# A change to a kernel

A Trainium2 kernel in raw Bass. Each change is traced through the code before it is run; then its result is given, and at the end why.

## The inputs

From the reference program:

~~~python
D_MODEL = 1024
BATCH = 1
SEQ = 1024
DEPTH = 1
ROPE_THETA = 500000.0
NORM_EPS = 1e-6
NEG_BIG = -1e30
MLA_HEADS = 8
MLA_NOPE_DIM = 64
MLA_ROPE_DIM = 32
MLA_V_DIM = 64
MLA_Q_RANK = 384
MLA_KV_RANK = 256
MLA_WIDTH = MLA_HEADS * MLA_V_DIM
Q_BLOCK = 128
DIL_HEADS = 8
DIL_HEAD_DIM = 64
DIL_WIDTH = DIL_HEADS * DIL_HEAD_DIM
DIL_ROT_DIM = DIL_HEAD_DIM // 4
DIL_BRANCHES = ((128, 1), (512, 4), (2048, 16))
MIX_WIDTH = MLA_WIDTH + DIL_WIDTH
IN_COLS = MLA_Q_RANK + MLA_KV_RANK + MLA_ROPE_DIM + 3 * DIL_WIDTH
N_EXPERTS = 16
EXPERT_FF = 1024
EC_CAPACITY_FACTOR = 2
N_MOD = 6
DEPTH_2 = 2
CTX_LEN = 256
GRID_W = 64
HEAD_DIM = 64
MIX_W = D_MODEL
A_HEADS = D_MODEL // (4 * HEAD_DIM)
A_DK = HEAD_DIM // 2
A_DV = HEAD_DIM
A_W = A_HEADS * HEAD_DIM
B_HEADS = 3 * D_MODEL // (8 * HEAD_DIM)
B_KV_HEADS = 2
B_W = B_HEADS * HEAD_DIM
B_KV_W = B_KV_HEADS * HEAD_DIM
C_HEADS = 3 * D_MODEL // (8 * HEAD_DIM)
C_W = C_HEADS * HEAD_DIM
WIN_H = 8
WIN_W = 16
EPS = 1e-6
def setup_inputs(seed=0):
    out = dict(first_inputs(seed))
    for name, value in second_inputs(seed + 1).items():
        if name != "x":
            out[name + "_2"] = value
    return out
def setup_inputs(seed=0):
    import zlib
    import numpy as np
    out = dict(_drawn_inputs(seed))
    spreads = {}
    factors = {'b_ada': 4.596,
     'g_mix': 8.0,
     'g_q': 8.0,
     'w_uq': 3.533,
     'g_kv': 8.0,
     'g_ffn': 5.449,
     'b_router': 8.0,
     'ctx_2': 3.383,
     'norm_g_2': 7.988,
     'b_ada_2': 8.0,
     'diff_q_norm_2': 8.0,
     'diff_k_norm_2': 8.0,
     'lambda_q1_2': 8.0,
     'lambda_k1_2': 8.0,
     'lambda_q2_2': 8.0,
     'lambda_k2_2': 8.0,
     'diff_subln_2': 8.0,
     'gqa_q_norm_2': 8.0,
     'gqa_k_norm_2': 8.0,
     'nat_q_norm_2': 8.0,
     'nat_k_norm_2': 8.0,
     'nat_rpb_2': 8.0}
    for name, (base, spread) in spreads.items():
        noise = np.random.default_rng([zlib.crc32(name.encode()), seed]).standard_normal(out[name].shape)
        drawn = base * np.exp(spread * noise) if base else spread * noise
        out[name] = jnp.asarray(drawn.astype(out[name].dtype))
    for name, factor in factors.items():
        out[name] = (out[name] * factor).astype(out[name].dtype)
    return out
~~~

## The kernel

This version passes the check below. Parts that the changes do not touch are left out, as marked.

~~~python
import itertools
import math
from contextlib import ExitStack
import concourse.bass as bass
import numpy as np
from concourse import mybir
F32 = mybir.dt.float32
F32R = mybir.dt.float32r
I32 = mybir.dt.int32
U32 = mybir.dt.uint32
ALU = mybir.AluOpType
ACT = mybir.ActivationFunctionType
AX = mybir.AxisListType
P = 128
D = 1024
KC = D // P
S = 1024
ST = S // P
CTX = 256
# ... lines 20 to 40 left out
GRID = 64
ROWS = S // GRID
# ... lines 43 to 50 left out
TC = P // ROWS
# ... lines 52 to 56 left out
def shape_constants():
# ... lines 58 to 61 left out
    row, col = (t % ROWS).astype(f), (t // ROWS).astype(f)
# ... lines 63 to 74 left out
    ci, r = np.arange(P)[:, None, None] // ROWS, np.arange(P)[:, None, None] % ROWS
    cj, kr = np.arange(3 * TC)[None, :, None], np.arange(ROWS)[None, None, :]
    r0 = np.clip(r - WH // 2, 0, ROWS - WH)
# ... lines 78 to 82 left out
def bias_layout(rpb):
    ci, r = np.arange(P)[:, None, None] // ROWS, np.arange(P)[:, None, None] % ROWS
    cj, kr = np.arange(3 * TC)[None, :, None], np.arange(ROWS)[None, None, :]
# ... lines 86 to 92 left out
def _build(nc, a, k, out, ctx):
# ... lines 94 to 96 left out
    def sem(name):
        sems.append(nc.alloc_semaphore(name))
        return sems[-1]
# ... lines 100 to 103 left out
    def keep(name, shape, dt=F32):
        return ctx.enter_context(nc.sbuf_tensor(name, shape, dt))
# ... lines 106 to 126 left out
    x_sb, x_part = twins(ctx, "x_sb", [P, ST * D])
# ... lines 128 to 136 left out
    h2_d = dram("h2_d", (S, D))
# ... lines 138 to 141 left out
    x_d, ctx_d = dram("x_d", (S, D)), dram("ctx_d", (CTX, D))
# ... lines 143 to 153 left out
    def mod_bias(first, count):
        for row, c0, c1 in [(a["b_ada"], 0, MOD1 // MN)] + [
                (a["b_ada_2"][l:l + 1, :], (MOD1 + l * MOD2) // MN, (MOD1 + (l + 1) * MOD2) // MN) for l in range(L2)]:
            lo, hi = max(c0, first), min(c1, first + count)
            if lo < hi:
                yield lo - first, hi - lo, row[:, (lo - c0) * MN:(hi - c0) * MN]
# ... lines 160 to 185 left out
    def stage_modulation():
# ... lines 187 to 192 left out
        with nc.sbuf_tensor("mod_cin", [P, KC, 3], F32) as c_in, \
# ... lines 194 to 220 left out
            def _(act):
                act.wait_ge(zeros, 1)
                mod_load_bias(act, b_sb, chunks[0], n, biases)
                act.dma_start(x_sb[:, :].rearrange("p (t d) -> p t d", d=D),
# ... lines 225 to 230 left out
                for t in range(ST):
                    scalar.activation(sqr[:, :], x_sb[:, t * D:(t + 1) * D], ACT.Square, accum_out=squares[:, t:t + 1])
# ... lines 233 to 261 left out
    def stage_norm(name, sources, g_row, hT, copies=(), ahead=None):
        kept = sem(f"{name}_kept")
        load, gcol, sq_in, sq_out = sem(f"{name}_ld"), sem(f"{name}_g"), sem(f"{name}_var"), sem(f"{name}_root")
        xn_full = sem(f"{name}_xn")
        t_full, a_free, v_free = sem(f"{name}_t"), sem(f"{name}_afree"), sem(f"{name}_vfree")
        n_src = len(sources)
        with nc.sbuf_tensor(f"{name}_cols", [P, 3 * n_src, KC], F32) as cols, \
# ... lines 269 to 275 left out
            def _(sp):
# ... lines 277 to 283 left out
                for dst, src in copies:
                    sp.dma_start(dst.rearrange("(t p) d -> p t d", p=P), src[:, :].rearrange("p (t d) -> p t d", d=D))\
                        .then_inc(kept, 16)
                sp.wait_ge(load, 48 * n_src)
                if copies:
                    sp.wait_ge(kept, 16 * len(copies))
            @block.scalar
            def _(act):
# ... lines 292 to 295 left out
                for i, (_, tiles, *_) in enumerate(sources):
                    if i == 0:
                        act.wait_ge(gcol, 1)
                    for t in range(tiles):
                        act.wait_ge(t_full, at + 1)
                        for c in range(KC // 2, KC):
                            scalar.activation(hT[:, c, at * P:(at + 1) * P], ps[:, at % 2, c, :], ACT.Identity,
# ... lines 303 to 306 left out
            def _(dve):
# ... lines 308 to 315 left out
                def scaled(at):
                    i, src, t = tiles_of[at]
                    if at >= 2:
                        dve.wait_ge(t_full, at - 1)
                    vector.tensor_scalar(xn[:, at % 2, :], src[:, t * D:(t + 1) * D], r[:, at:at + 1], None, ALU.mult)
                    dve.drain().then_inc(xn_full, 1)
                def modulated(at):
                    i = tiles_of[at][0]
                    dve.wait_ge(t_full, at + 1)
                    for c in range(KC // 2):
                        vector.tensor_scalar(hT[:, c, at * P:(at + 1) * P], ps[:, at % 2, c, :],
# ... lines 327 to 335 left out
            def _(pe):
                for at in range(total):
# ... lines 338 to 343 left out
                    mm.then_inc(t_full, 1)
# ... lines 345 to 352 left out
    def stage_product(name, hT, hT_part, nt, w, N, dst, ring):
# ... lines 354 to 359 left out
        store = [sem(f"{name}_st{j}") for j in range(2)]
        half = nt // 2
        wv = w.rearrange("(k p) n -> p k n", p=P)
        dv = dst.rearrange("(t p) n -> p t n", p=P)
        with ExitStack() as st_:
# ... lines 365 to 393 left out
            def _(act):
                def features(t):
                    tok = slice(t * P, (t + 1) * P)
                    scalar.activation(hH[:, :, tok].bitcast(F32R), hT[:, :, tok], ACT.Copy)
                    act.drain().then_inc(h_high, 1)
                def weights_high(n, i):
                    c0, c1 = pieces[i]
                    if i == 0:
                        act.wait_ge(w_in[n % 2], 16 * (n // 2 + 1))
                    scalar.activation(wH[:, n % 2, c0:c1, :].bitcast(F32R), w_sb[:, n % 2, c0:c1, :], ACT.Copy)
# ... lines 404 to 419 left out
            def _(dve):
                for t in range(nt):
                    tok = slice(t * P, (t + 1) * P)
                    dve.wait_ge(h_high, t + 1)
                    vector.tensor_tensor(hT_part[:, :, tok].bitcast(F32R), hT[:, :, tok], hH[:, :, tok], ALU.subtract)
                    dve.drain().then_inc(h_low, 1)
                    if t == 0:
                        for i, (c0, c1) in enumerate(pieces):
                            dve.wait_ge(w_high, i + 1)
                            vector.tensor_tensor(w_part[:, 0, c0:c1, :].bitcast(F32R), w_sb[:, 0, c0:c1, :],
                                                 wH[:, 0, c0:c1, :], ALU.subtract)
# ... lines 431 to 439 left out
            def _(pool):
                for n in range(tiles):
                    if n + 1 < tiles:
                        for i, (c0, c1) in enumerate(pieces):
                            w_ = (slice(None), (n + 1) % 2, slice(c0, c1), slice(None))
                            pool.wait_ge(w_high, (n + 1) * NP_ + i + 1)
                            pool.tensor_tensor(w_part[w_].bitcast(F32R), w_sb[w_], wH[w_], ALU.subtract).then_inc(w_low, 1)
                    pool.wait_ge(act_out, (n + 1) * half)
                    pool.wait_ge(dve_out, (n + 1) * half)
# ... lines 449 to 502 left out
    def stage_heads1():
# ... lines 504 to 516 left out
        with ExitStack() as st_:
            sb = lambda nm, shape: st_.enter_context(nc.sbuf_tensor(f"{n}_{nm}", shape, F32))
# ... lines 519 to 565 left out
            def _(dve):
                h = ROPE // 2
                def tables(t):
                    return [rot1[:, t, m:m + 1, c0:c1] for c0, c1 in ((0, 16), (16, NF)) for m in range(2)]
# ... lines 570 to 590 left out
                def heads(t):
# ... lines 592 to 596 left out
                    for b in range(2):
# ... lines 598 to 600 left out
                        for m, (half, w) in enumerate(((0, cosm), (1, sinm), (0, sinm), (1, cosm))):
                            vector.tensor_tensor(tmp[m][:, hs, :], qv[:, :, NOPE + half * h:NOPE + (half + 1) * h],
# ... lines 603 to 621 left out
            def _(act):
# ... lines 623 to 649 left out
                def finished(t):
                    if t >= 2:
                        act.wait_ge(t_st[t % 2], 128 * (t // 2))
                    for u, (m, c0, c1) in enumerate(UNITS):
                        act.wait_ge(tr, t * NU + (u + 1))
                        scale = (qscale, 1.0, 64 ** -0.5, 1.0)[m]
                        scalar.activation(outT[m][:, t % 2, LOW, c0:c1, :], tps[:, u % 2, 0:c1 - c0, :], ACT.Copy, scale=scale)
# ... lines 657 to 674 left out
            def _(pe):
# ... lines 676 to 680 left out
                def finished(t):
# ... lines 682 to 686 left out
                    for u, (m, c0, c1) in enumerate(UNITS):
                        if t * NU + u >= 2:
                            pe.wait_ge(ev, t * NU + u - 1)
                        for c in range(c0, c1):
                            mm = tensor.transpose(tps[:, u % 2, c - c0, :], srcs[m][:, c * P:(c + 1) * P], ident[:, :])
# ... lines 692 to 716 left out
            @block.gpsimd
            def _(pool):
                for t in range(ST):
                    for m in range(4):
                        pool.wait_ge(high, t * 4 + m + 1)
                        o = outT[m][:, t % 2]
                        pool.tensor_tensor(o[:, LOW].bitcast(F32R), o[:, LOW], o[:, HIGH], ALU.subtract).then_inc(low, 1)
    def stage_attention(name, loops, pp, addr, dq, sk, tiles, add_bias=None, extra=None,
                        aside=None, prepare=None, apart=False):
        nq, nt_k, dv = len(tiles), sk // P, 64
        steps = [(p, t, j) for p in range(pp) for t in range(nq) for j in range(2)]
        n, M = len(steps), len(steps) // 2
        RING = 4
        ld = [sem(f"{name}_ld{b}") for b in range(2)]
        ex0, tr0 = sem(f"{name}_ex0"), sem(f"{name}_tr0")
        sc, mx, ex, tr, eva, evd, pv, oc, ft, od = (
            sem(f"{name}_{s}") for s in ("sc", "mx", "ex", "tr", "eva", "evd", "pv", "oc", "ft", "od"))
        st = [sem(f"{name}_st{b}") for b in range(2)]
        stored = [sem(f"{name}_ok{b}") for b in range(2)]
        pv_credit = nq + 1
        wide = dq > 64
        stack = {32: [((HIGH, LOW, HIGH, LOW), (HIGH, HIGH, LOW, LOW))] * 2,
                 64: [((HIGH, LOW), (HIGH, HIGH))] * 2}.get(dq)
        count = [sum(b - a_ for a_, b in r) for r in tiles]
        spans = [[(0, r[0][1] - r[0][0]), (512, 512 + r[1][1] - r[1][0])] if apart and len(r) == 2 else
                 [(0, min(w, 512)), (512, w)] if w > 512 else [(0, w)] for r, w in zip(tiles, count)]
        widest = max(s[-1][1] for s in spans)
# ... lines 744 to 753 stand in the diff
        def parts_before(g):
            return sum(by_dve(t) is not None for _, t, _ in steps[:g])
        def starts(t):
            return (0, 512) if apart else itertools.accumulate([0] + [b - a_ for a_, b in tiles[t][:-1]])
        def pieces(t):
            for at, (a_, b) in zip(starts(t), tiles[t]):
                while a_ < b:
                    m = min(b - a_, 512 - at % 512)
                    yield at, a_, m
                    at, a_ = at + m, a_ + m
        def chunks(t):
            return [(at + i * P, c) for at, (a_, b) in zip(starts(t), tiles[t]) for i, c in enumerate(range(a_ // P, b // P))]
        def operands(b, q_, k_):
            if wide:
                for x in (HIGH, LOW):
                    yield qT[0:dq, x, b], q_[x]
                    for j in range(2):
                        yield kT[0:dq, x, b, j], k_[x][j]
                return
            for j in range(2):
                for m, (qx, kx) in enumerate(zip(*stack[j])):
                    rows = slice(m * dq, (m + 1) * dq)
                    yield qT[rows, 0, b, j], q_[qx][:, j, :]
                    yield kT[rows, 0, b, j], k_[kx][j]
                if dq == 64:
                    for m in range(2):
# ... lines 780 to 795 left out
        with ExitStack() as st_:
            sb = lambda nm, shape: st_.enter_context(nc.sbuf_tensor(f"{name}_{nm}", shape, F32))
# ... lines 798 to 801 left out
            prob, pT = sb("prob", [P, SB, widest]), sb("pT", [P, 2, 2, widest])
            nm = sb("nm", [P, SB])
            den, rd = sb("den", [P, RING, 2, 2]), sb("rd", [P, 2])
            oT, o = sb("oT", [P, P]), sb("o", [P, 2, nq, 2 * dv])
            ps = [st_.enter_context(nc.psum_tensor(f"{name}_ps{b}", [P, banks * 512], F32)) for b in range(SB)]
# ... lines 807 to 810 left out
            if extra is not None:
                extra_ready = sem(f"{name}_extra")
            if aside is not None:
                aside_done = sem(f"{name}_aside")
            @block.sync
            def _(sp):
                if extra is not None:
                    extra(sp, extra_ready)
                def body(it):
                    for p in range(pp):
                        b = p % 2
                        q_, k_, v_, _ = addr(it, p)
                        sp.wait_ge(pv, it * M + (p * nq + 1))
                        for dst, src in operands(b, q_, k_):
                            sp.dma_start(dst, src).then_inc(ld[b], 16)
                        for m, vj in enumerate(v_):
                            sp.dma_start(v[:, b, :, m * dv:(m + 1) * dv], vj.rearrange("(t p) d -> p t d", p=P)).then_inc(ld[b], 16)
                iterate(sp, body)
                if aside is not None:
                    sp.wait_ge(aside_done, 16 * aside(sp, aside_done))
            @block.tensor
            def _(pe):
                credit(pe, pv, pv_credit)
                def body(it):
                    def scores(h):
                        p, t, j = steps[h]
                        if t == 0 and j == 0:
# ... lines 838 to 845 stand in the diff
                                                   start=i == 0, stop=i == len(ab) - 1)
                        mm.then_inc(sc, 1)
                    def transposes(h):
# ... lines 849 to 855 stand in the diff
                                mm.then_inc(tr0, 1)
                        if by_dve(t):
                            mm.then_inc(tr, 1)
                    def values(m, second):
                        p, t, _ = steps[2 * m]
                        ch = chunks(t)
                        half = -(-len(ch) // 2)
                        if not second:
                            pe.wait_ge(eva, it * n + (2 * m + 2))
                            pe.wait_ge(evd, it * n + (2 * m + 2))
                        for c in range(half, len(ch)) if second else range(half):
                            for j in range(2):
                                at, key = ch[c]
                                mm = tensor.matmul(po[j * dv:(j + 1) * dv, 0:P], v[:, p % 2, key, j * dv:(j + 1) * dv],
                                                   pT[:, m % 2, j, at:at + P], start=c == 0, stop=c == len(ch) - 1)
                        if second:
                            mm.then_inc(pv, 1)
                    def turned(m):
                        pe.wait_ge(oc, it * M + (m + 1))
                        if m:
                            pe.wait_ge(od, it * M + m)
                        tensor.transpose(pf[:, 0:P], oT[:, :], ident[:, :]).then_inc(ft, 1)
                    for h in range(n + 4 + LAG):
                        g = h - LAG
                        if h < n:
                            scores(h)
                        if 0 <= g < n:
                            transposes(g)
                        if g % 2 == 0 and g >= 4:
                            turned((g - 4) // 2)
                        if g % 2 == 0 and 2 <= g < n + 2:
                            values((g - 2) // 2, False)
                        if g % 2 and 3 <= g < n + 3:
                            values((g - 3) // 2, True)
                iterate(pe, body)
            @block.vector
            def _(dve):
                if extra is not None:
                    dve.wait_ge(extra_ready, 16)
                if prepare is not None:
                    prepare(dve)
                def body(it):
                    def turned_part(g):
                        if 0 <= g < n:
                            p, t, j = steps[g]
                            if by_dve(t):
                                dve.wait_ge(tr, it * parts_before(n) + parts_before(g + 1))
                                cols = slice(*by_dve(t))
                                vector.tensor_copy(pT[:, g // 2 % 2, j, cols], ps[g % SB][:, cols])
                                dve.drain()
                            credit(dve, evd, 1)
                    for h in range(n + 4 + LAG):
                        g = h - LAG
# ... lines 909 to 915 stand in the diff
                            dve.drain()
                            if t == 0:
                                dve.wait_ge(stored[p % 2], turn(it, p))
                            dve.wait_ge(ft, it * M + (m + 1))
                            for j in range(2):
                                s = slice(j * dv, (j + 1) * dv)
                                vector.tensor_scalar(o[:, p % 2, t, s], pf[:, s], rd[:, j:j + 1], None, ALU.mult)
                            dve.drain().then_inc(od, 1)
                        if h < n:
                            p, t, j = steps[h]
                            dve.wait_ge(sc, it * n + (h + 1))
                            most = nm[:, h % SB:h % SB + 1]
                            if add_bias is not None:
                                pause(dve, ticks)
                                add_bias(dve, ps[h % SB], most, p, j, t)
                            else:
                                vector.tensor_reduce(most, ps[h % SB][:, 0:count[t]], AX.X, ALU.max, negate=True)
                            dve.drain().then_inc(mx, 1)
                        turned_part(g)
                iterate(dve, body)
            @block.scalar
            def _(act):
                def body(it):
                    for h in range(n + 3 + LAG):
                        g = h - LAG
                        if g % 2 == 0 and g >= 4:
                            m = (g - 4) // 2
                            act.wait_ge(pv, it * M + (m + 1 + pv_credit))
                            if m:
                                act.wait_ge(ft, it * M + m)
                            scalar.activation(oT[:, :], po[:, 0:P], ACT.Copy)
                            act.drain().then_inc(oc, 1)
                        if 0 <= g < n:
                            p, t, j = steps[g]
                            act.wait_ge(tr0, it * n + (g + 1))
                            cols = slice(*by_act(t))
                            scalar.activation(pT[:, g // 2 % 2, j, cols], ps[g % SB][:, cols], ACT.Copy)
                            act.drain().then_inc(eva, 1)
                        if h < n:
                            p, t, j = steps[h]
                            m = h // 2
                            act.wait_ge(mx, it * n + (h + 1))
# ... lines 958 to 965 stand in the diff
                                                      accum_out=den[:, m % RING, x, j:j + 1])
                                act.drain().then_inc((ex0, ex)[x], 1)
                iterate(act, body)
            @block.gpsimd
            def _(pool):
                for b in range(2):
                    credit(pool, stored[b], 1)
                def body(it):
                    for p in range(pp):
                        b = p % 2
                        pool.wait_ge(od, it * M + (p + 1) * nq)
                        pool.dma_start(addr(it, p)[3].rearrange("(t p) d -> p t d", p=P), o[:, b]).then_inc(st[b], 16)
                        pool.wait_ge(st[b], turn(it, p) * 16)
                        credit(pool, stored[b], 1)
                iterate(pool, body)
    def stage_out(name, w_sb, w_part, nt, load_tile, make_y, gates, targets, n_loads, setup=None, n_setup=0,
                  setup_dve=None, setup_act=None, on_act=None, bufs=None, store=None, squared=False):
        gl, y_full, t_full, y_high, y_low, w_high, w_low, mm_done, out_done = (
            sem(f"{name}_{s}") for s in ("gl", "y", "t", "yhigh", "ylow", "whigh", "wlow", "mm", "out"))
        tl = [sem(f"{name}_in{j}") for j in range(2)]
        summed, stored = sem(f"{name}_summed"), sem(f"{name}_stored")
        with ExitStack() as st_:
            sb = lambda nm, shape: st_.enter_context(nc.sbuf_tensor(f"{name}_{nm}", shape, F32))
            g_sb = sb("g", [P, len(targets), D])
            yT, tmp = sb("yT", [P, 2, 2, KC, P]), sb("tmp", [P, D])
            wH = sb("wH", [P, KC, D])
            env = bufs(sb) if bufs else None
# ... lines 993 to 1000 left out
            def _(sp):
# ... lines 1002 to 1006 left out
                for t in range(1, nt):
                    if t >= 2:
                        sp.wait_ge(t_full, t - 1)
# ... lines 1010 to 1012 left out
            def _(pe):
                def transposes(t):
# ... lines 1015 to 1019 left out
                    mm.then_inc(t_full, 1)
# ... lines 1021 to 1038 left out
            def _(act):
                def weights_high(c0, c1):
                    for c in range(c0, c1):
# ... lines 1042 to 1046 left out
                for t in range(nt + 3):
                    if t < nt:
                        if on_act:
                            on_act(act, t, tl[t % 2], env)
                        act.wait_ge(t_full, t + 1)
# ... lines 1052 to 1064 left out
            def _(dve):
                def weights_low(c0, c1):
                    for c in range(c0, c1):
# ... lines 1068 to 1076 left out
                        dve.wait_ge(tl[t % 2], (t // 2 + 1) * 16 * n_loads)
                        if make_y:
                            make_y(dve, t, y_sb, env)
                            dve.drain()
                        credit(dve, y_full, 1)
                    if 1 <= t <= nt:
                        dve.wait_ge(y_high, t)
                        vector.tensor_tensor(yT[:, (t - 1) % 2, LOW].bitcast(F32R), tp[:, :, :], yT[:, (t - 1) % 2, HIGH],
                                             ALU.subtract)
                        dve.drain().then_inc(y_low, 1)
                    if t == 1:
                        weights_low(W0, KC)
                    if t >= 2:
                        m, x_, at = where[t - 2]
                        dve.wait_ge(mm_done, t - 1)
                        vector.tensor_tensor(tmp[:, :], ps[:, t % 2, :], g_sb[:, m, :], ALU.mult)
                        dve.drain().then_inc(out_done, 1)
                        xt = x_[:, at * D:(at + 1) * D]
                        vector.tensor_tensor(xt, xt, tmp[:, :], ALU.add)
                        dve.drain().then_inc(summed, 1)
            if store:
                @block.gpsimd
                def _(pool):
                    for t in range(nt):
                        pool.wait_ge(summed, t + 1)
                        store(pool, t, stored)
                    pool.wait_ge(stored, 16 * TC * nt)
# ... lines 1104 to 1111 stand in the diff
        mod_ps, mod_rows, mod_zero, mod_b, mod_out = (sem(f"{n}_{s}") for s in ("mps", "mrows", "mzero", "mb", "mout"))
        n_bias = 4 * len(list(mod_bias(chunks[0], NM)))
        with ExitStack() as st_:
            sb = lambda nm, shape: st_.enter_context(nc.sbuf_tensor(f"{n}_{nm}", shape, F32))
            mw_sb, mrow, mb_sb = sb("mw", [P, MW, KC, MN]), sb("mrow", [P, NM, MC4]), sb("mb", [P, NM, MC4])
            gb, scb, shb = sb("g", [P, D]), sb("sc", [P, D]), sb("sh", [P, D])
            wr, br = sb("wr", [P, KC, E]), sb("br", [P, E])
            ss = squares[:, 0:ST]
            rt, r, tm = (sb(x, [P, ST]) for x in ("rt", "r", "tm"))
            h2 = sb("h2", [P, 2, D])
            hT = sb("hT", [P, KC, P])
            lgt, aff = sb("lgt", [P, E]), sb("aff", [P, E])
            nm, den, rd = sb("nm", [P, 1]), sb("den", [P, 1]), sb("rd", [P, 1])
            tp = st_.enter_context(nc.psum_tensor(n + "_tp", [P, KC, P], F32))
            mp = st_.enter_context(nc.psum_tensor(n + "_mp", [P, MW, 512], F32))
            lp = st_.enter_context(nc.psum_tensor(n + "_lp", [P, 512], F32))
            ap_ = st_.enter_context(nc.psum_tensor(n + "_ap", [P, 2, 512], F32))
            block = st_.enter_context(nc.Block())
            @block.sync
            def _(sp):
                sp.dma_start(gb[:, :], over_partitions(a["g_ffn"], D)).then_inc(ld, 16)
                sp.dma_start(scb[:, :], over_partitions(mod_d[0:1, 4 * D:5 * D], D)).then_inc(ld, 16)
                sp.dma_start(shb[:, :], over_partitions(mod_d[0:1, 3 * D:4 * D], D)).then_inc(ld, 16)
                sp.dma_start(wr[:, :, :], a["w_router"][0].rearrange("(k p) e -> p k e", p=P)).then_inc(ld, 16)
                sp.dma_start(br[:, :], over_partitions(a["b_router"], E)).then_inc(ld, 16)
                for i, t in enumerate(chunks):
                    if i >= MW:
                        sp.wait_ge(mod_ps, i - MW + 1)
                    sp.dma_start(mw_sb[:, i % MW], mod_weights(t)).then_inc(mod_w[i % MW], 16)
                    if i == 0:
                        sp.wait_ge(mod_zero, 1)
                        mod_load_bias(sp, mb_sb, chunks[0], NM, mod_b)
                sp.wait_ge(ld, 80)
                sp.wait_ge(mod_rows, NM)
                mod_store(sp, mrow, chunks[0], NM, mod_out)
                sp.wait_ge(mod_out, 16 * 4)
            @block.scalar
            def _(act):
                act.wait_ge(var, 1)
                scalar.activation(rt[:, :], ss, ACT.Sqrt)
                act.drain().then_inc(root, 1)
                for t in range(ST):
                    act.wait_ge(t_full, t + 1)
                    if t:
# ... lines 1156 to 1166 stand in the diff
                rstd(dve, var, root, ss, rt[:, :], r[:, :], tm[:, :], 1)
                vector.memset(mb_sb[:, :, :], 0.0)
                dve.drain().then_inc(mod_zero, 1)
                dve.wait_ge(ld, 80)
                vector.scalar_tensor_tensor(gb[:, :], scb[:, :], 1.0, gb[:, :], ALU.add, ALU.mult)
                dve.drain().then_inc(gd, 1)
# ... lines 1173 to 1179 stand in the diff
                    vector.tensor_tensor(h2[:, b, :], h2[:, b, :], shb[:, :], ALU.add)
                    dve.drain().then_inc(h_full, 1)
                features(0)
                dve.wait_ge(mod_b, 16 * n_bias)
                for t in range(ST):
                    if t + 1 < ST:
                        features(t + 1)
                    dve.wait_ge(lg, t + 1)
                    vector.tensor_tensor(lgt[:, :], lp[:, 0:E], br[:, :], ALU.add)
                    dve.drain()
                    vector.tensor_reduce(nm[:, :], lgt[:, :], AX.X, ALU.max, negate=True)
                    dve.drain().then_inc(soft, 1)
                    dve.wait_ge(ex, t + 1)
                    vector.reciprocal(rd[:, :], den[:, :])
                    dve.drain()
                    vector.tensor_scalar(aff[:, :], aff[:, :], rd[:, 0:1], None, ALU.mult)
                    dve.drain().then_inc(soft_out, 1)
                    mod_sum(dve, t, mrow, mb_sb, mp, mod_ps, mod_rows)
                    dve.wait_ge(at_full, t + 1)
                    vector.tensor_copy(affT[:, t * P:(t + 1) * P], ap_[0:E, t % 2, 0:P])
                dve.drain().then_inc(at_out, 1)
            @block.tensor
            def _(pe):
                def turned(t):
                    pe.wait_ge(h_full, t + 1)
                    if t:
                        pe.wait_ge(hT_full, t)
                    for c in range(KC):
                        mm = tensor.transpose(tp[:, c, :], h2[:, t % 2, c * P:(c + 1) * P], ident[:, :])
                    mm.then_inc(t_full, 1)
                pe.wait_ge(ld, 80)
                turned(0)
                for t in range(ST):
                    pe.wait_ge(hT_full, t + 1)
                    if t:
                        pe.wait_ge(soft, t)
                    for c in range(KC):
                        mm = tensor.matmul(lp[:, 0:E], hT[:, c, :], wr[:, c, :], start=c == 0, stop=c == KC - 1)
                    mm.then_inc(lg, 1)
                    if t + 1 < ST:
                        turned(t + 1)
                    mod_product(pe, t, mw_sb, mp, mod_w, mod_rows, mod_ps)
                    pe.wait_ge(soft_out, t + 1)
                    tensor.transpose(ap_[0:E, t % 2, 0:P], aff[:, :], ident[:, :]).then_inc(at_full, 1)
# ... lines 1224 to 1236 stand in the diff
        order = [(GATE, 0), (UP, 0)]
        for e in range(1, E):
            order += [(GATE, e), (UP, e), (DOWN, e - 1)]
        order += [(DOWN, E - 1)]
        return [(m, e, s_) for m, e in order for s_ in range(4)]
    def expert_rows(m, e, s_):
        return (a["w_gate"][0], a["w_up"][0], a["w_down"][0])[m][e, s_ * 2 * P:(s_ + 1) * 2 * P, :]\
            .rearrange("(k p) n -> p k n", p=P)
    def stage_choose(affT, gate_c, idx_c, to_c, ring, wl):
        chunks = MOD_CHOICE
        NM = len(chunks)
        mod_w = [sem(f"ch_mw{j}") for j in range(MW)]
        mod_ps, mod_rows, mod_zero, mod_b, mod_out = (sem(f"ch_{s}") for s in ("mps", "mrows", "mzero", "mb", "mout"))
        n_bias = 4 * len(list(mod_bias(chunks[0], NM)))
        found, tp_full = sem("ch_found"), sem("ch_t")
        with nc.sbuf_tensor("ch_vals", [E, CAP], F32) as vals, nc.sbuf_tensor("ch_idx", [E, CAP], U32) as idx, \
                nc.sbuf_tensor("ch_idxf", [E, CAP], F32) as idxf, \
                nc.sbuf_tensor("ch_row", [E, CAP], U32) as row, nc.sbuf_tensor("ch_col", [E, CAP], U32) as col, \
                nc.sbuf_tensor("ch_rowf", [E, CAP], F32) as rowf, nc.sbuf_tensor("ch_colf", [E, CAP], F32) as colf, \
                nc.sbuf_tensor("ch_mw", [P, MW, KC, MN], F32) as mw_sb, \
                nc.sbuf_tensor("ch_mrow", [P, NM, MC4], F32) as mrow, nc.sbuf_tensor("ch_mb", [P, NM, MC4], F32) as mb_sb, \
                nc.psum_tensor("ch_mp", [P, MW, 512], F32) as mp, \
                nc.psum_tensor("ch_ps", [P, 3, 512], F32) as ps, nc.Block() as block:
            @block.sync
            def _(sp):
                def experts(c0, c1):
                    for c, (m, e, s_) in list(enumerate(expert_chunks()))[c0:c1]:
# ... lines 1264 to 1276 left out
            def _(dve):
# ... lines 1278 to 1294 left out
                vector.tensor_single_scalar(col[:, :], idx[:, :], GRID - 1, ALU.bitwise_and)
# ... lines 1296 to 1299 left out
                vector.scalar_tensor_tensor(rowf[:, :], colf[:, :], float(ROWS), rowf[:, :], ALU.mult, ALU.add)
# ... lines 1301 to 1314 left out
    def stage_experts(gate_c, idx_c, to_c, w_sb, w_part, wl):
        n = "ex"
# ... lines 1317 to 1327 left out
        with ExitStack() as st_:
            sb = lambda nm, shape, dt=F32: st_.enter_context(nc.sbuf_tensor(f"{n}_{nm}", shape, dt))
            wH = sb("high", [P, HL, 2, D])
            gt = x_sb[:, 0:D]
            xe, xT, sg, h, hT, y = sb("xe", [P, D]), sb("xT", [P, 2, KC, P]), sb("sg", [P, D]), sb("h", [P, D]), \
                sb("hT", [P, 2, KC, P]), sb("y", [P, D])
# ... lines 1334 to 1343 left out
            def _(pool):
                def gather(e):
                    pause(pool, ticks)
                    pool.indirect_dma_start(xe[:, :], None, h2_d, bass.IndirectOffsetOnAxis(ap=idx_c[:, e:e + 1], axis=0))\
                        .then_inc(gath, 16)
                def scatter(e):
# ... lines 1350 to 1353 left out
                    pool.indirect_dma_start(x_d, bass.IndirectOffsetOnAxis(ap=to_c[:, e:e + 1], axis=0), y[:, :], None,
# ... lines 1355 to 1370 left out
            def _(pe):
# ... lines 1372 to 1383 left out
                def chunk(c):
                    m, e, s_ = chunks[c]
                    lhs, out_ = ((xT, pg), (xT, pu), (hT, pd))[m]
# ... lines 1387 to 1413 left out
            def _(act):
# ... lines 1415 to 1432 left out
                def hidden(e):
# ... lines 1434 to 1436 left out
                    scalar.activation(hT[:, HIGH].bitcast(F32R), pd[:, :].rearrange("p (c t) -> p c t", t=P), ACT.Copy)
# ... lines 1438 to 1453 left out
            def _(dve):
# ... lines 1455 to 1464 left out
                def turned(e):
                    dve.wait_ge(hT_high, e + 1)
                    vector.tensor_tensor(hT[:, LOW].bitcast(F32R), pd[:, :].rearrange("p (c t) -> p c t", t=P), hT[:, HIGH],
# ... lines 1468 to 1498 left out
    def stage_close1():
# ... lines 1500 to 1503 left out
        with ExitStack() as st_:
            sb = lambda nm, shape: st_.enter_context(nc.sbuf_tensor(f"{n}_{nm}", shape, F32))
# ... lines 1506 to 1509 left out
            def _(sp):
                for t in range(ST):
                    sp.dma_start(x_sb[:, t * D:(t + 1) * D], x_d[t * P:(t + 1) * P, :]).then_inc(xl[t], 16)
# ... lines 1513 to 1516 left out
            def _(act):
# ... lines 1518 to 1522 left out
                for i, (t0, t1) in enumerate(halves_):
                    for t in range(t0, t1):
                        act.wait_ge(xl[t], 16)
                        summed(x_sb[:, t * D:(t + 1) * D], ss[:, t:t + 1])
# ... lines 1527 to 1530 left out
                for t in range(ST):
                    act.wait_ge(normed, t + 1)
                    summed(x_sb[:, t * D:(t + 1) * D], squares[:, t:t + 1])
            @block.vector
            def _(dve):
                for i, (t0, t1) in enumerate(halves_):
# ... lines 1537 to 1541 left out
                    for t in range(t0, t1):
                        xt = x_sb[:, t * D:(t + 1) * D]
                        vector.scalar_tensor_tensor(xt, xt, r[:, t:t + 1], gf[:, :], ALU.mult, ALU.mult)
                        dve.drain().then_inc(normed, 1)
    def stage_project2(l, hT, hT_part, ring, last):
        n = f"pr{l}"
        N, LAG, RAW, ZR, WS = 512, 3, 2, 2, 3
# ... lines 1549 to 1580 left out
        with ExitStack() as st_:
            sb = lambda nm, shape: st_.enter_context(nc.sbuf_tensor(f"{n}_{nm}", shape, F32))
# ... lines 1583 to 1602 left out
            def _(pe):
# ... lines 1604 to 1612 left out
                for g in range(len(steps) + LAG):
                    if g < len(steps):
# ... lines 1615 to 1622 left out
                        c0, c1 = wanted(c, t)
                        for kk in range(KC):
# ... lines 1625 to 1627 left out
                            for m, (x, w) in enumerate(((hH, wH), (hH, w_part), (hL, wH))):
                                mm = tensor.matmul(ps[:, g % 4, c0:c1], x.bitcast(F32R), w[:, i % WS, kk, c0:c1].bitcast(F32R),
                                                   start=kk == 0 and m == 0, stop=kk == KC - 1 and m == 2)
                        mm.then_inc(mm_done, 1)
                    if g - LAG in qk:
                        transposes(g - LAG)
            @block.scalar
            def _(act):
# ... lines 1636 to 1643 left out
                def features(t):
                    scalar.activation(high_of(t).rearrange("p (k s) -> p k s", s=P).bitcast(F32R),
                                      hT[:, :, t * P:(t + 1) * P], ACT.Copy)
# ... lines 1647 to 1659 left out
                for g in range(len(steps) + LAG + 1):
                    if g < len(steps):
# ... lines 1662 to 1664 left out
                        if w < N:
# ... lines 1666 to 1668 left out
                            c0, c1 = max(w, wanted(c, t)[0]), wanted(c, t)[1]
                            scalar.activation(rb[:, i % RAW, c0:c1], ps[:, g % 4, c0:c1], ACT.Copy)
# ... lines 1671 to 1681 left out
                    if g - LAG in qk:
                        turned(g - LAG)
# ... lines 1684 to 1686 left out
            def _(dve):
                def low(part, x, high):
                    vector.tensor_tensor(part.bitcast(F32R), x, high, ALU.subtract)
                for t in range(ST2 + 1):
                    if t < ST2:
                        dve.wait_ge(h_high, t + 1)
                        low(hT_part[:, :, t * P:(t + 1) * P], hT[:, :, t * P:(t + 1) * P], high_of(t).rearrange("p (k s) -> p k s", s=P))
# ... lines 1694 to 1744 left out
            def _(pool):
                for g in range(len(steps) + LAG):
                    if g in raw:
# ... lines 1748 to 1751 left out
                        c0, c1 = max(w, wanted(c, t)[0]), wanted(c, t)[1]
                        pool.dma_start(proj2[t * P:(t + 1) * P, c * N + c0:c * N + c1], rb[:, i % RAW, c0:c1]).then_inc(rs[i % RAW], 16)
                    if g - LAG in qk:
                        c, t = steps[g - LAG]
                        q, nm_ = qk.index(g - LAG), QK[c][0] // P
# ... lines 1757 to 1769 left out
    def stage_out2(l, w_sb, w_part, last):
# ... lines 1771 to 1799 left out
        def load_tile(sp, t, s, y_sb, e):
# ... lines 1801 to 1803 left out
            for c0, cols, g0 in ((0, 256, GA0), (256, 384, GB0), (640, 384, GN0)):
                sp.dma_start(e["gin"][:, j, c0:c0 + cols], proj2[tok, g0:g0 + cols]).then_inc(s, 16)
# ... lines 1806 to 1832 left out
        def store_tile(pool, t, s):
            for ci in range(TC):
                pool.dma_start(by_columns(out[0])[ci][:, t, :], x_sb[ci * ROWS:(ci + 1) * ROWS, t * D:(t + 1) * D]).then_inc(s, 16)
        targets = [(x_sb, ST)] + ([] if last else [(ctx_sb, CT)])
# ... lines 1837 to 1845 left out
    def first_block():
        stage_angles()
        with ExitStack() as held:
            hT, hT_part = twins(held, "hT1", [P, KC, S])
            ring, ahead = weight_ring(held, "p1", a["w_in"][0], IN1 // 6, (0, 1))
            stage_norm("n1", [(x_sb, ST, 0, D, 0)], a["g_mix"], hT, ahead=ahead)
            stage_product("p1", hT, hT_part, ST, a["w_in"][0], IN1 // 6, proj1, ring)
# ... lines 1853 to 1883 left out
        stage_out("o1", w_out, w_out_part, ST, load_y, None, [(0, 2 * D)], [(x_sb, ST)], 1, squared=True)
        ctx1.close()
        with nc.sbuf_tensor("gate_c", [P, E], F32) as gate_c, nc.sbuf_tensor("idx_c", [P, E], U32) as idx_c, \
                nc.sbuf_tensor("to_c", [P, E], U32) as to_c:
            with nc.sbuf_tensor("affT", [E, S], F32) as affT, ExitStack() as held:
# ... lines 1889 to 1894 left out
    def second_layer(l, last):
        base = MOD1 + l * MOD2
        with ExitStack() as held:
            hT, hT_part = twins(held, f"hT2{l}", [P, KC, S2])
            ring, ahead = weight_ring(held, f"pr{l}", a["w_in_2"][l], 512, COLUMN_TILES[0:3])
            stage_norm(f"n2{l}", [(x_sb, ST, 1, base + D, base), (ctx_sb, CT, 2, base + D, base)],
                       a["norm_g_2"][l:l + 1, :], hT, copies=[(x_d, x_sb), (ctx_d, ctx_sb)], ahead=ahead)
            stage_project2(l, hT, hT_part, ring, last)
# ... lines 1903 to 1915 left out
        def streams(sp, s):
            for dst, src in ((x_sb, x_d), (ctx_sb, ctx_d)):
# ... lines 1918 to 1925 left out
        with nc.sbuf_tensor(f"G{l}", [P, HC, NEARB], F32) as G, nc.sbuf_tensor(f"nearm{l}", [P, 1, NEARK + 2 * P], F32) as mask, \
# ... lines 1927 to 1948 left out
            def bias(dve, scores, most, p, j, t):
                c0, c1 = (512, 512 + CTX) if t < ST else (0, CTX)
                vector.tensor_tensor_reduce(scores[:, c0:c1], scores[:, c0:c1], zeros[:, :], -1.0,
# ... lines 1952 to 1959 left out
            stage_attention(f"ac{l}", 1, 3, near, HD, S2, tiles, bias, prepare=masked, apart=True,
# ... lines 1961 to 1988 left out
~~~

## The check

Each version is built for the chip and then run in the instruction-level simulator with its race detector on. The run must end, and the outputs must be finite and agree with the reference within bounds. A version can fail by a data race, a semaphore race, a deadlock, NaN or inf, wrong values, a read of memory that it has not written, or a refusal by the build. The simulator fills memory that was never written with NaN and refuses most reads of bytes that still belong to an earlier tile. The race detector takes semaphore waits and drains, with what follows from them, as order. Queue order serves between TensorE's matmuls and transposes, except in the row-tile case below; on another engine it does not order a compute instruction's write after an earlier compute instruction's read, whatever the distance. It also counts as data races, when nothing orders them, two engines on one PSUM bank and 32-partition quadrant, reads included; two matmuls from different row tiles of one tiling mode into one bank and quadrant; and two Pool instructions in which different Q7 cores both read or both write the same 16 partitions, the cores being counted from each operand's start partition. A wait on an engine's compute instruction covers its earlier compute instructions. Most reads of SBUF or PSUM bytes last written under another tensor's name are refused, padding included.

## Change 1, to the kernel above

~~~diff
--- before.py
+++ after.py
@@ -744,10 +744,12 @@
         banks = -(-widest // 512)
         SB = 6 // banks
         LAG = SB - 1
+        rises = [s if apart or len(s) == 1 else [(0, s[-1][1])] if SB == 3 else
+                 [(0, (banks - 1) * 512), ((banks - 1) * 512, s[-1][1])] for s in spans]
         def by_act(t):
             if len(spans[t]) == 1 or (add_bias is not None and not apart):
                 return (0, spans[t][-1][1])
-            return spans[t][0] if apart else (0, (banks - 1) * 512)
+            return spans[t][0] if apart else (0, 512)
         def by_dve(t):
             c0, c1 = by_act(t)[1], spans[t][-1][1]
             return (max(c0, spans[t][-1][0]), c1) if c0 < c1 else None
@@ -838,8 +840,9 @@
                             pe.wait_ge(ld[p % 2], turn(it, p) * 16 * (n_loads + 2))
                         if h >= SB:
                             pe.wait_ge(eva, it * n + (h - LAG))
-                            pe.wait_ge(evd, it * n + (h - LAG))
                         for at, key, m in pieces(t):
+                            if h >= SB and (at == 512 or by_act(t) != (0, 512)):
+                                pe.wait_ge(evd, it * n + (h - LAG))
                             ab = passes(p % 2, j, t * P, key, m)
                             for i, (q, kk) in enumerate(ab):
                                 mm = tensor.matmul(ps[h % SB][:, at:at + m], q.bitcast(F32R), kk.bitcast(F32R),
@@ -849,7 +852,7 @@
                         t = steps[h][1]
                         pe.wait_ge(ex0, it * n + (h + 1))
                         for c, _ in chunks(t):
-                            if len(spans[t]) == 2 and c == spans[t][1][0]:
+                            if len(rises[t]) == 2 and c == rises[t][1][0]:
                                 pe.wait_ge(ex, it * n + (h + 1))
                             mm = tensor.transpose(ps[h % SB][:, c:c + P], prob[:, h % SB, c:c + P], ident[:, :])
                             if c + P == by_act(t)[1]:
@@ -909,7 +912,7 @@
                         if g % 2 and g >= 5:
                             m = (g - 5) // 2
                             p, t, _ = steps[2 * m]
-                            if len(spans[t]) == 2:
+                            if len(rises[t]) == 2:
                                 vector.tensor_tensor(den[:, m % RING, 0, :], den[:, m % RING, 0, :], den[:, m % RING, 1, :], ALU.add)
                                 dve.drain()
                             vector.reciprocal(rd[:, :], den[:, m % RING, 0, :])
@@ -958,8 +961,8 @@
                             if m >= RING:
                                 act.wait_ge(od, it * M + (m - RING + 1))
                             for x in range(2):
-                                if x < len(spans[t]):
-                                    c0, c1 = spans[t][x]
+                                if x < len(rises[t]):
+                                    c0, c1 = rises[t][x]
                                     scalar.activation(prob[:, h % SB, c0:c1], ps[h % SB][:, c0:c1], ACT.Exp,
                                                       bias=nm[:, h % SB:h % SB + 1],
                                                       scale=-1.0 if add_bias is not None else 1.0,
@@ -1104,8 +1107,9 @@
     def stage_router(affT):
         n = "rt"
         ld, var, root, gd, kept = (sem(f"{n}_{s}") for s in ("ld", "var", "root", "gd", "kept"))
-        h_full, t_full, hT_full, lg, soft, ex, at_full, at_out, st, soft_out = (
-            sem(f"{n}_{s}") for s in ("h", "t", "hT", "lg", "max", "ex", "aT", "aTo", "st", "so"))
+        h_full, t_full, hT_full, lg, soft, ex, at_full, at_out, soft_out = (
+            sem(f"{n}_{s}") for s in ("h", "t", "hT", "lg", "max", "ex", "aT", "aTo", "so"))
+        st = [sem(f"{n}_st{j}") for j in range(2)]
         chunks = MOD_ROUTER
         NM = len(chunks)
         mod_w = [sem(f"{n}_mw{j}") for j in range(MW)]
@@ -1156,11 +1160,14 @@
                         act.wait_ge(lg, t)
                     scalar.activation(hT[:, :, :], tp[:, :, :], ACT.Copy)
                     act.drain().then_inc(hT_full, 1)
+                    act.dma_start(h2_d[t * P:(t + 1) * P, :], h2[:, t % 2, :]).then_inc(st[t % 2], 16)
                     act.wait_ge(soft, t + 1)
                     if t:
                         act.wait_ge(at_full, t)
                     scalar.activation(aff[:, :], lgt[:, :], ACT.Exp, bias=nm[:, 0:1], accum_out=den[:, 0:1])
                     act.drain().then_inc(ex, 1)
+                for j in range(2):
+                    act.wait_ge(st[j], 16 * (ST // 2))
             @block.vector
             def _(dve):
                 vector.tensor_scalar(ss, ss, 1.0 / D, EPS, ALU.mult, ALU.add)
@@ -1173,7 +1180,7 @@
                 def features(t):
                     b = t % 2
                     if t >= 2:
-                        dve.wait_ge(st, 16 * (t - 1))
+                        dve.wait_ge(st[t % 2], 16 * (t // 2))
                     vector.scalar_tensor_tensor(h2[:, b, :], x_sb[:, t * D:(t + 1) * D], r[:, t:t + 1], gb[:, :],
                                                 ALU.mult, ALU.mult)
                     dve.drain()
@@ -1224,13 +1231,11 @@
             @block.gpsimd
             def _(pool):
                 pool.wait_ge(gd, 1)
-                for t in range(ST):
-                    pool.wait_ge(h_full, t + 1)
-                    pool.dma_start(h2_d[t * P:(t + 1) * P, :], h2[:, t % 2, :]).then_inc(st, 16)
-                    pool.wait_ge(st, 16 * (t + 1))
-                    pool.dma_start(x_d.rearrange("(c r) d -> r c d", r=ROWS)[t * P // GRID:(t + 1) * P // GRID],
-                                   x_sb[:, t * D:(t + 1) * D]).then_inc(kept, 16)
-                pool.wait_ge(kept, 16 * ST)
+                for r in range(ROWS):
+                    t, half = r // (P // GRID), r % (P // GRID)
+                    pool.dma_start(x_d.rearrange("(c r) d -> r c d", r=ROWS)[r],
+                                   x_sb[half * GRID:(half + 1) * GRID, t * D:(t + 1) * D]).then_inc(kept, 16)
+                pool.wait_ge(kept, 16 * ROWS)
     EX_RING = 11
     def expert_chunks():
         GATE, UP, DOWN = range(3)
~~~

### Trace

1. Hunks in order.
 - `rises` is new and `by_act` now ends at 512 for a non-apart two-span tile without a bias. These touch PSUM `ps[b]`, with `banks` banks each.
 - PE `scores`: the `evd` wait moves inside the piece loop under a condition.
 - PE `transposes`: the `ex` wait keys on `rises`.
 - DVE: the `den` sum keys on `rises`.
 - ACT: the Exp ranges come from `rises`; `prob`, `den`, `ex0` and `ex` are touched.
 - Router: `st` becomes two semaphores, the `h2_d` store moves from Pool to ACT, and `features` waits on `st[t % 2]`.
 - Router Pool: the `x_d` copy becomes 16 DMAs on `kept`, and the `h_full` and `st` waits go.

2. Geometry. `SB = 6 // banks`, so one bank gives SB 6, two give SB 3 and three give SB 2. With width 1024 (SB 3) `rises` is [(0,1024)]. With width 1280 (SB 2) it is [(0,1024),(1024,1280)]. Single spans and apart tiles keep their spans. Could `rises` come out reversed? That needs SB 2 and a tile wider than 512 but under 1024. The tile lists are in left-out lines. The printed constants give S2 = 1024 + 256 keys, and 256 for context alone, and neither falls in that range.

3. Exp on ACT, SB 3. `for x in range(2)` contains `if x < len(rises[t])`, and the drain `act.drain().then_inc((ex0, ex)[x], 1)` stands beside the `if`, not inside it. For a single rise x=0 runs Exp over 0:1024 into `den[...,0,j]` and raises `ex0`. At x=1 only `ex` rises. Both counts still go up by one per step, so `it * n + (h + 1)` stays right. The Trainium skill allows a ScalarE PSUM free dimension of 4K, so a 1024-column read across two banks is legal.

4. Is `den[...,1,j]` read without being written? DVE adds slot 1 only under `len(rises[t]) == 2`, the same test that makes ACT write it. With SB 3 the sum is whole in slot 0, and `vector.reciprocal(rd, den[..., 0, :])` reads that. With SB 2 the two partial sums are added. What orders the read after Exp? At m, DVE has gone through earlier `sc` waits, whose PE scores followed `eva` of those steps. Near the tail it has waited on earlier `ft`, which follows `oc` from ACT, issued after those Exps. This holds for both rise counts.

5. Transposes overwrite the scores in place.
 - SB 3: PE waits `ex0`, raised after all 1024 columns were read, so no second wait is needed.
 - SB 2: `ex0` covers 0:1024. Chunks 0, 128, ..., 896 write banks 0 and 1 while ACT may still read bank 2. Chunk 1024 equals `rises[t][1][0]` and waits `ex`. No bank is shared.

6. `by_act` at (0,512). `tr0` fires at `c + P == 512`, after chunk 384. ACT then copies bank 0 while PE writes bank 1 and beyond. `by_dve` is (max(512, 512), 1280), and DVE copies it after `tr`, which follows the last chunk. Together 0:512 and 512:1280 cover `pT`. For SB 2, ACT formerly copied 0:1024, and no remaining line counts on that split. A bias without apart keeps the whole width on ACT, with `by_dve` None and `tr0` at the final chunk.

7. The moved `evd` wait, SB 2, h=2. PE waits `eva` ≥ 1, so ACT's copy of step 0 is done. The piece at 0 has m ≤ 512 and writes bank 0 of `ps[0]` without `evd`. Can DVE still touch that bank? Its copy of step 0 reads 512:1280, banks 1 and 2. Its max over bank 0 came before `mx`, Exp, `ex0`, transposes, `tr0` and `eva`, so it is ordered. The piece at 512 waits `evd` ≥ 1, and the piece at 1024 follows it on the queue. `m = min(b - a_, 512 - at % 512)` breaks at every bank edge, so a width above 512 always has a piece at 512.

8. Could the earlier occupant have been a different tile whose DVE part lay in bank 0? `by_dve` starts at no less than `spans[t][-1][0]`, which is 512 for any two-span tile; a single span gives None. A current tile whose `by_act` differs from (0,512) waits before its first piece. A tile exactly 512 wide skips `evd` but writes bank 0 only. `values` still waits `evd` at 2m+2, so its reads of `pT` and the loop edge keep their order.

9. Router ACT store, t=0. ACT waits `t_full` 1. PE raised that after waiting `h_full` 1, which follows DVE's drain on `h2[0]`, so the data is ordered through PE. `h2` and `h2_d` are SBUF and DRAM with equal dtype, a plain DMA on ACT's hardware queue. Do two DMAs in flight share a semaphore? The Trainium skill warns that intermediate counts then mislead. `features(2)` waits `st[0]` ≥ 16, the whole of DMA 0. DMA 2 is issued only after `h_full` 3 and `t_full` 3, so it follows that completion. At t=7 `features` waits `st[1]` ≥ 48, which is DMAs 1, 3 and 5.

10. Does the new wait close a cycle? DVE trip 6 calls `features(7)`, needing DMA 5, which ACT issues in trip 5 before its `soft` 6 wait. ACT trip 5 needs `t_full` 6, from PE's `turned(5)` in trip 4, from `features(5)` in DVE trip 4. All precede DVE trip 6. The last waits are 16 * 4 = 64 on each semaphore, matching four DMAs.

11. DVE overwriting `h2[b]` must also follow PE's reads. `features(t+2)` runs in DVE trip t+1, after trip t passed `lg` t+1, which follows `hT_full` t+1 and the transposes of t.

12. Pool copy. r=0 gives t 0, half 0 with partitions 0:64; r=1 gives 64:128; r=15 gives t 7, half 1. The destination `[r]` is [64,1024] and so is the source, in the same row mapping as the former two-row slice. `x_sb` is only read in this stage, so dropping the `h_full` wait exposes nothing. Sixteen DMAs share `kept`, but the only wait is the total 256.

13. Names: the old scalar `st` has no remaining use in the printed router lines. One semaphore is added, and no buffer grows.

14. Forecast. The riskiest new access is PE's score write into bank 0 ahead of `evd`; the `eva` wait together with `by_dve` starting at 512 closes it. The remaining doubt is the left-out tile lists. No fault was found, so a pass is expected.

Verdict before the run: it passes the check (chance of passing: 88 in 100).

### Result

The version passed the check. It also gave the right result on a Trainium2 chip.

## Why change 1 passed

A near version failed with a semaphore race:

~~~text
SemaphoreRace: DVE (I-8714) waits for semaphore $166 rt_st >= 16, which can be met by Activation (I-8601) (incremented it to 16) and also by Activation (I-8609) (incremented it to 32): on hardware the wait may pass after either.
~~~

From that version to this one:

~~~diff
--- before.py
+++ after.py
@@ -1108,6 +1108,7 @@
         n = "rt"
         ld, var, root, gd, kept = (sem(f"{n}_{s}") for s in ("ld", "var", "root", "gd", "kept"))
-        h_full, t_full, hT_full, lg, soft, ex, at_full, at_out, st, soft_out = (
-            sem(f"{n}_{s}") for s in ("h", "t", "hT", "lg", "max", "ex", "aT", "aTo", "st", "so"))
+        h_full, t_full, hT_full, lg, soft, ex, at_full, at_out, soft_out = (
+            sem(f"{n}_{s}") for s in ("h", "t", "hT", "lg", "max", "ex", "aT", "aTo", "so"))
+        st = [sem(f"{n}_st{j}") for j in range(2)]
         chunks = MOD_ROUTER
         NM = len(chunks)
@@ -1160,5 +1161,5 @@
                     scalar.activation(hT[:, :, :], tp[:, :, :], ACT.Copy)
                     act.drain().then_inc(hT_full, 1)
-                    act.dma_start(h2_d[t * P:(t + 1) * P, :], h2[:, t % 2, :]).then_inc(st, 16)
+                    act.dma_start(h2_d[t * P:(t + 1) * P, :], h2[:, t % 2, :]).then_inc(st[t % 2], 16)
                     act.wait_ge(soft, t + 1)
                     if t:
@@ -1166,5 +1167,6 @@
                     scalar.activation(aff[:, :], lgt[:, :], ACT.Exp, bias=nm[:, 0:1], accum_out=den[:, 0:1])
                     act.drain().then_inc(ex, 1)
-                act.wait_ge(st, 16 * ST)
+                for j in range(2):
+                    act.wait_ge(st[j], 16 * (ST // 2))
             @block.vector
             def _(dve):
@@ -1179,5 +1181,5 @@
                     b = t % 2
                     if t >= 2:
-                        dve.wait_ge(st, 16 * (t - 1))
+                        dve.wait_ge(st[t % 2], 16 * (t // 2))
                     vector.scalar_tensor_tensor(h2[:, b, :], x_sb[:, t * D:(t + 1) * D], r[:, t:t + 1], gb[:, :],
                                                 ALU.mult, ALU.mult)
~~~

The easiest place to break was the router's `h2_d` store. In the kernel before the change, Pool issued each store and then ran `pool.wait_ge(st, 16 * (t + 1))`, so only one store was in flight on `st`. The change moves the store to ACT and drops that wait.

ACT can issue store 1 before DVE reaches `features(2)`: its `t_full` 2 needs only `features(1)`, which runs earlier, in DVE trip 0. The near version kept one `st`. Its message says the DVE wait `rt_st >= 16` can be met by Activation I-8601 (to 16) and by I-8609 (to 32). The first two increments of `st` are stores 0 and 1, and the only wait on it for 16 is that of `features(2)`, `16 * (2 - 1)`. The rule that decides is in the message; the Trainium skill's DMA page gives the chip side: partial increments of a later DMA can fill the count.

Here `.then_inc(st[t % 2], 16)` and `dve.wait_ge(st[t % 2], 16 * (t // 2))` separate the two slots. Store 2 shares `st[0]` with store 0, but is issued after `t_full` 3, which needs `features(2)`, which has already waited for 16. The final wait, 16 * 4 = 64 per semaphore, is a full total.

In the attention stage, the early score write waits `eva`, while `by_dve` starts at 512 or later.

The trace in hindsight. Step 9 decided it: it asked whether two stores in flight share a semaphore and showed that store 2 follows store 0's completion. Steps 7 and 8 closed the moved `evd` wait.

Two false steps, both at SB 3. The first is in step 4, "With SB 3 the sum is whole in slot 0". An `apart` tile with two spans keeps two rises. The `ac` stage's bias reaches `512 + CTX` = 768 columns, which makes two banks and SB 3, and there the sum is still split over slots 0 and 1. The test `len(rises[t]) == 2`, quoted in the same step, adds them, so the conclusion holds. The second is the SB 3 line of step 5, "no second wait is needed": for such an `apart` tile `ex0` covers only the first span, and its chunk at 512, equal to `rises[t][1][0]`, does wait for `ex`, so the order holds there too.

Step 2 rested on left-out tile lists. The pass settles that doubt for the shapes used; the chip run separately gave right values.

To carry over. When a DMA store moves to another queue and loses the wait after each issue, check whether a second store can be in flight on the same semaphore before an intermediate count is waited on. With a semaphore per buffer slot, check also that the slot's next store can be issued only after that wait, or only after the increments that the wait counts.
